# A change to a kernel

A Trainium2 kernel in Tile for eight cores. Each change is traced through the code before it is run; then its result is given, and at the end why.

## The reference

~~~python
import jax, jax.numpy as jnp
from jax import lax
import numpy as np
D_MODEL = 1024
BATCH = 1
SEQ = 1024
DEPTH = 1
CHUNK = 64
N_META = 16
D_MIX = D_MODEL
D_ATTN = D_MIX // 2
HEAD_DIM = 64
N_HEADS = D_ATTN // HEAD_DIM
D_POOL = D_MIX - D_ATTN
POOL_WINDOWS = (2, 4, 8, 16)
N_POOL_GROUPS = len(POOL_WINDOWS)
POOL_GROUP_DIM = D_POOL // N_POOL_GROUPS
D_IN = 3 * D_ATTN + N_HEADS + D_POOL
D_FF = ((8 * D_MODEL + 3 * 256 - 1) // (3 * 256)) * 256
Q_BLOCK = 128
EPS = 1e-6
kernel_name = "hymba_fox_poolformer_block"
def _rmsnorm(x, w):
    x32 = x.astype(jnp.float32)
    y = x32 * lax.rsqrt(jnp.mean(x32 * x32, axis=-1, keepdims=True) + EPS)
    return (y * w.astype(jnp.float32)).astype(x.dtype)
def _forgetting_attention(q, k, v, cum_logf):
    L = q.shape[2]
    scale = HEAD_DIM ** -0.5
    outs = []
    for q0 in range(0, L, Q_BLOCK):
        q1 = min(q0 + Q_BLOCK, L)
        qb = q[:, :, q0:q1]
        kp = k[:, :, :q1]
        vp = v[:, :, :q1]
        s = jnp.einsum("bhqd,bhkd->bhqk", qb, kp).astype(jnp.float32) * scale
        s = s + (cum_logf[:, :, q0:q1, None] - cum_logf[:, :, None, :q1])
        t_idx = jnp.arange(q0, q1)[:, None]
        s_idx = jnp.arange(q1)[None, :]
        s = jnp.where(s_idx <= t_idx, s, -jnp.inf)
        p = jax.nn.softmax(s, axis=-1).astype(v.dtype)
        outs.append(jnp.einsum("bhqk,bhkd->bhqd", p, vp))
    return jnp.concatenate(outs, axis=2)
def _trailing_mean_minus_self(u, window):
    L = u.shape[1]
    cs = jnp.concatenate([jnp.zeros_like(u[:, :1]), jnp.cumsum(u, axis=1)], axis=1)
    t = jnp.arange(L)
    lo = jnp.maximum(t + 1 - window, 0)
    total = cs[:, 1:] - cs[:, lo]
    count = (t + 1 - lo).astype(jnp.float32)[None, :, None]
    return total / count - u
def _layer(h, norm1_w, w_in, b_fgate, q_norm_w, k_norm_w, w_pool, pool_scale,
           w_out, norm2_w, w_gate, w_up, w_down):
    B, L, _ = h.shape
    n1 = _rmsnorm(h, norm1_w)
    proj = n1 @ w_in.astype(h.dtype)
    q, k, v, fg, u = jnp.split(
        proj, [D_ATTN, 2 * D_ATTN, 3 * D_ATTN, 3 * D_ATTN + N_HEADS], axis=-1)
    q = _rmsnorm(q.reshape(B, L, N_HEADS, HEAD_DIM), q_norm_w).transpose(0, 2, 1, 3)
    k = _rmsnorm(k.reshape(B, L, N_HEADS, HEAD_DIM), k_norm_w).transpose(0, 2, 1, 3)
    v = v.reshape(B, L, N_HEADS, HEAD_DIM).transpose(0, 2, 1, 3)
    log_f = jax.nn.log_sigmoid((fg + b_fgate.astype(fg.dtype)).astype(jnp.float32))
    cum_logf = jnp.cumsum(log_f.transpose(0, 2, 1), axis=-1)
    a_out = _forgetting_attention(q, k, v, cum_logf)
    a_out = a_out.transpose(0, 2, 1, 3).reshape(B, L, D_ATTN)
    u32 = u.astype(jnp.float32)
    pooled = jnp.stack(
        [_trailing_mean_minus_self(u32[..., g * POOL_GROUP_DIM:(g + 1) * POOL_GROUP_DIM], w)
         for g, w in enumerate(POOL_WINDOWS)], axis=2).astype(h.dtype)
    p_out = jnp.einsum("blgc,gcd->blgd", pooled, w_pool.astype(h.dtype)).reshape(B, L, D_POOL)
    p_out = p_out * pool_scale.astype(h.dtype)
    mix = jnp.concatenate([a_out, p_out], axis=-1) @ w_out.astype(h.dtype)
    h = h + mix
    n2 = _rmsnorm(h, norm2_w)
    ffn = (jax.nn.silu(n2 @ w_gate.astype(h.dtype)) * (n2 @ w_up.astype(h.dtype))) @ w_down.astype(h.dtype)
    return h + ffn
def setup_float32(seed: int = 0) -> dict:
    key = jax.random.key(0)
    ks = jax.random.split(key, 16)
    x = jax.random.normal(ks[0], (BATCH, SEQ, D_MODEL), jnp.float32)
    meta_tokens = jax.random.normal(ks[1], (N_META, D_MODEL), jnp.float32)
    norm1_w = 1.0 + 0.05 * jax.random.normal(ks[2], (DEPTH, D_MODEL), jnp.float32)
    w_in = jax.random.normal(ks[3], (DEPTH, D_MODEL, D_IN), jnp.float32) * D_MODEL ** -0.5
    w_in = w_in.at[:, :, 3 * D_ATTN:3 * D_ATTN + N_HEADS].multiply(0.1)
    b_fgate = 2.0 + 2.0 * jax.random.uniform(ks[4], (DEPTH, N_HEADS), jnp.float32)
    q_norm_w = 1.0 + 0.05 * jax.random.normal(ks[5], (DEPTH, HEAD_DIM), jnp.float32)
    k_norm_w = 1.0 + 0.05 * jax.random.normal(ks[6], (DEPTH, HEAD_DIM), jnp.float32)
    w_pool = jax.random.normal(ks[7], (DEPTH, N_POOL_GROUPS, POOL_GROUP_DIM, POOL_GROUP_DIM),
                               jnp.float32) * POOL_GROUP_DIM ** -0.5
    pool_scale = 1.0 + 0.1 * jax.random.normal(ks[8], (DEPTH, D_POOL), jnp.float32)
    w_out = jax.random.normal(ks[9], (DEPTH, D_MIX, D_MODEL), jnp.float32) * D_MIX ** -0.5
    norm2_w = 1.0 + 0.05 * jax.random.normal(ks[10], (DEPTH, D_MODEL), jnp.float32)
    w_gate = jax.random.normal(ks[11], (DEPTH, D_MODEL, D_FF), jnp.float32) * D_MODEL ** -0.5
    w_up = jax.random.normal(ks[12], (DEPTH, D_MODEL, D_FF), jnp.float32) * D_MODEL ** -0.5
    w_down = jax.random.normal(ks[13], (DEPTH, D_FF, D_MODEL), jnp.float32) * D_FF ** -0.5
    return {"x": x, "meta_tokens": meta_tokens, "norm1_w": norm1_w, "w_in": w_in,
            "b_fgate": b_fgate, "q_norm_w": q_norm_w, "k_norm_w": k_norm_w,
            "w_pool": w_pool, "pool_scale": pool_scale, "w_out": w_out,
            "norm2_w": norm2_w, "w_gate": w_gate, "w_up": w_up, "w_down": w_down}
def reference_float32(x, meta_tokens, norm1_w, w_in, b_fgate, q_norm_w, k_norm_w, w_pool,
              pool_scale, w_out, norm2_w, w_gate, w_up, w_down):
    B = x.shape[0]
    meta = jnp.broadcast_to(meta_tokens.astype(x.dtype)[None], (B, N_META, D_MODEL))
    h = jnp.concatenate([meta, x], axis=1)
    for layer in range(DEPTH):
        h = _layer(h, norm1_w[layer], w_in[layer], b_fgate[layer], q_norm_w[layer],
                   k_norm_w[layer], w_pool[layer], pool_scale[layer], w_out[layer],
                   norm2_w[layer], w_gate[layer], w_up[layer], w_down[layer])
    return h[:, N_META:]
_drawn_inputs = setup_float32
def setup_float32(seed=0):
    import zlib
    import numpy as np
    out = dict(_drawn_inputs(seed))
    spreads = {}
    factors = {'q_norm_w': 6.835, 'k_norm_w': 6.639}
    for name, (base, spread) in spreads.items():
        noise = np.random.default_rng([zlib.crc32(name.encode()), seed]).standard_normal(out[name].shape)
        drawn = base * np.exp(spread * noise) if base else spread * noise
        out[name] = __import__('jax').numpy.asarray(drawn.astype(out[name].dtype))
    for name, factor in factors.items():
        out[name] = (out[name] * factor).astype(out[name].dtype)
    return out
def setup_inputs():
    return {k: jnp.asarray(v).astype(jnp.bfloat16) for k, v in setup_float32(0).items()}
def reference(**inputs):
    out = reference_float32(**{k: v.astype(jnp.float32) for k, v in inputs.items()})
    return jax.tree.map(lambda v: v.astype(jnp.bfloat16), out)
~~~

## The kernel

This version passes the check below.

~~~python
import numpy as np
import ml_dtypes
from concourse import bass, mybir
from concourse.libnrt import PhysicalAddress, get_dma_mask_from_physical, logical_to_physical_core_id
BF = mybir.dt.bfloat16
F32 = mybir.dt.float32
AF = mybir.ActivationFunctionType
ALU = mybir.AluOpType
AX = mybir.AxisListType.X
EPS = 1e-6
NEG = -1e30
WINDOWS = (2, 4, 8, 16)
NHOLD = 15
def input_shard_spec():
    every = ("core_a", "core_b", "hbm")
    return {"x": (None, every, None), "b_fgate": (None, every), "w_gate": (None, None, "hbm"),
            "w_up": (None, None, "hbm"), "w_down": (None, "hbm", None)}
def _tables():
    ident = np.eye(128, dtype=np.float32)
    k = np.arange(128)[:, None]
    t = np.arange(128)[None, :]
    mask_q = np.where(t > k, NEG, 0.0)
    mask_k = np.where(k > t, NEG, 0.0)
    cst = np.concatenate([ident, mask_q, mask_k], 1).astype(ml_dtypes.bfloat16)
    bands = []
    for r in range(8):
        w = WINDOWS[r // 2]
        a0 = np.where((k <= t) & (k > t - w), 1.0 / w, 0.0) - ident
        a1 = np.where(k - 128 > t - w, 1.0 / w, 0.0)
        bands.append(np.concatenate([a0, a1], 1))
    band = np.stack(bands).astype(ml_dtypes.bfloat16)
    tri = np.where(k <= t, 0.0, -1.0)
    f = np.concatenate([tri, np.ones((128, 128))], 1).astype(np.float32)
    return cst, band, f
def kernel(tc, ins, outs):
    nc = tc.nc
    out = outs[0]
    x = ins["x"][0]
    meta = ins["meta_tokens"]
    w_in = ins["w_in"][0]
    w_pool = ins["w_pool"][0]
    w_out = ins["w_out"][0]
    w_gate = ins["w_gate"][0]
    w_up = ins["w_up"][0]
    w_down = ins["w_down"][0]
    DFF = w_gate.shape[1]
    NF = DFF // 128
    cst_np, band_np, f_np = _tables()
    t_cst = nc.inline_tensor(cst_np)
    t_band = nc.inline_tensor(band_np)
    t_f = nc.inline_tensor(f_np)
    SYNC = mybir.DependencyInfo(mybir.DependencyClass.Sync, mybir.DependencyReason.DATA)
    with tc.sbuf_pool(name="cst", bufs=1) as cp, \
            tc.sbuf_pool(name="wts", bufs=1) as wp, \
            tc.sbuf_pool(name="work", bufs=2) as sp, \
            tc.psum_pool(name="ps", bufs=2) as pp:
        def T(shape, dt, name):
            return cp.tile(shape, dt, name=name)
        def PS(shape, dt, tag):
            return pp.tile(shape, dt, name="ps" + tag, tag=tag, bufs={"A": 5, "S": 3}[tag])
        rP = T([64, 8, 128], BF, "rP")
        rT = T([128, 4, 128], BF, "rT")
        hxo = T([128, 1024], BF, "hxo")
        hxp = T([128, 1024], BF, "hxp")
        rso = T([128, 1], F32, "rso")
        rsp = T([128, 1], F32, "rsp")
        cst = T([128, 384], BF, "cst")
        band = T([128, 256], BF, "band")
        ftab = T([128, 256], F32, "ftab")
        ident = cst[:, 0:128]
        eps = T([128, 1], F32, "eps")
        one = T([128, 1], F32, "one")
        xo = T([128, 1024], BF, "xo")
        xm = T([16, 1024], BF, "xm")
        w1 = T([128, 8, 257], BF, "w1")
        prn = T([1, 1024], BF, "prn")
        onr = T([1, 128], BF, "onr")
        n2r = T([128, 1024], BF, "n2r")
        prm = T([6, 128], BF, "prm")
        prb = T([128, 6], BF, "prb")
        prf = T([128, 6], F32, "prf")
        bfv = T([128, 1], BF, "bfv")
        bfl = T([128, 1], F32, "bfl")
        wk = T([128, 1], F32, "wk")
        wpl = T([64, 8, 128], BF, "wpl")
        qk = T([128, 9, 2, 128], BF, "qk")
        vu = T([128, 9, 3, 64], BF, "vu")
        mp = [T([128, 128], BF, f"mp{j}") for j in range(3)]
        zm = T([128, 9], F32, "zm")
        lf = T([128, 9], F32, "lf")
        incl = T([128, 9], F32, "incl")
        zero9 = T([128, 9], F32, "zero9")
        kT = T([128, 9, 128], BF, "kT")
        qT = T([128, 8, 128], BF, "qT")
        aT = T([64, 8, 128], BF, "aT")
        poT = T([64, 8, 128], BF, "poT")
        r0 = T([16, 1], F32, "r0")
        rown = T([128, 1], F32, "rown")
        woP = wp.tile([128, 4, 1024], BF, name="woP")
        woA = wp.tile([128, 4, 1024], BF, name="woA")
        ep_cm = tc.sbuf_pool(name="early", bufs=1)
        ep = ep_cm.__enter__()
        xTa = [ep.tile([128, 8, 512], BF, name=f"xTa{h}") for h in range(2)]
        cc_cm = tc.collective(replica_groups=[list(range(8))],
                              shared_outs=[e[:] for e in xTa] + [rP[:], rT[:], hxp[:], rsp[:]], sems=5)
        with cc_cm as cc, tc.manual_schedule():
            nc.scalar.preload_act_table_set("natural_log_exp_and_others")
            def loadw(eng, pid, n, c0):
                return eng.dma_start(out=w1[:, :, n * 64:n * 64 + 64],
                                     in_=w_in[:, bass.ds(pid * 64 + c0, 64)].rearrange("(k p) n -> p k n", p=128))
            nc.sync.dma_start(out=xo[:], in_=x[:, :])
            nc.gpsimd.dma_start(out=cst[:], in_=t_cst[:, :])
            nc.scalar.dma_start(out=prn[:], in_=ins["norm1_w"][0:1, :])
            nc.gpsimd.dma_start(out=xm[:], in_=meta[:, :])
            nc.vector.memset(prm[:], 0.0)
            nc.vector.memset(onr[:], 1.0)
            pid_s = nc.sync.partition_id()
            for n, c0 in enumerate((0, 512, 1024, 1544)):
                loadw(nc.sync, pid_s, n, c0)
            nc.sync.dma_start(out=w1[:, :, 256:257],
                              in_=w_in[:, bass.ds(pid_s + 1536, 1)].rearrange("(k p) n -> p k n", p=128))
            nc.gpsimd.dma_start(out=bfv[:], in_=ins["b_fgate"][0:1, 0:1].to_broadcast([128, 1]))
            nc.gpsimd.dma_start(out=prm[0:4, :], in_=ins["pool_scale"][0].rearrange("(k p) -> k p", p=128))
            nc.gpsimd.dma_start(out=prm[4:5, 0:64], in_=ins["q_norm_w"][0:1, :])
            nc.gpsimd.dma_start(out=prm[5:6, 0:64], in_=ins["k_norm_w"][0:1, :])
            xT0 = ep.tile([128, 8, 128], BF, name="xT0")
            nc.vector.memset(xT0[:], 0.0)
            nc.vector.memset(eps[:], EPS)
            nc.vector.memset(one[:], 1.0)
            nc.vector.memset(zero9[:], 0.0)
            nc.vector.memset(wk[:], 1.0)
            nc.vector.memset(qk[:], 0.0)
            nc.vector.memset(qk[:, :, 0, 64:66], 1.0)
            nc.vector.memset(qk[:, :, 1, 96:97], -1.0)
            nc.vector.memset(qk[:, :, 0, 67:68], 1.0)
            nc.vector.memset(qk[0:112, 0, 1, 67:68], NEG)
            nc.vector.memset(vu[:, :, 1, :], 1.0)
            for m_ in mp:
                nc.vector.memset(m_[:], 0.0)
            bulk = []
            def load(dst, src):
                d = nc.sync.dma_start(out=dst, in_=src)
                prev = bulk[-3] if len(bulk) >= 3 else xsend
                tc.add_manual_dep(d.ins, prev.ins.name, SYNC, reason="pace")
                bulk.append(d)
                return d
            FC = [(c, min(512, DFF - c)) for c in range(0, DFF, 512)]
            wgu = [wp.tile([128, 2, 8, n], BF, name=f"wgu{c}") for c, n in FC]
            wdn = wp.tile([128, NF, 1024], BF, name="wdn")
            todo = []
            for h in range(2):
                s = slice(2 * h, 2 * h + 2)
                todo.append((woP[:, s, :], w_out[512 + 256 * h:768 + 256 * h].rearrange("(g d) n -> d g n", d=128)))
            wA = w_out[0:512].rearrange("(p a) n -> p a n", a=4)
            for h in range(2):
                todo.append((woA[:, :, h * 512:h * 512 + 512], wA[:, :, h * 512:h * 512 + 512]))
            wd = w_down.rearrange("(f p) n -> p f n", p=128)
            for (c, n), wt in zip(FC, wgu):
                for h, w in ((0, w_gate), (1, w_up)):
                    for kk in (0, 4):
                        todo.append((wt[:, h, kk:kk + 4, 0:n],
                                     w[kk * 128:kk * 128 + 512, c:c + n].rearrange("(k p) n -> p k n", p=128)))
            for f in range(0, NF, 3):
                todo.append((wdn[:, f:min(f + 3, NF), :], wd[:, f:min(f + 3, NF), :]))
            def invroot(dst, ss, n):
                lnx = sp.tile([n, 1], F32, name="lnx", bufs=2)
                nc.scalar.activation(lnx[:], ss, AF.Ln, bias=eps[0:n, :], scale=1.0 / 1024)
                nc.scalar.activation(dst, lnx[:], AF.Exp, scale=-0.5)
            def warm(n):
                ps = PS([128, 384], F32, "A")
                for _ in range(n):
                    nc.tensor.matmul(ps[:], lhsT=ident, rhs=cst[:], start=True, stop=True)
            n1b = []
            for h in range(2):
                n1b.append(PS([128, 512], F32, "A"))
                nc.tensor.matmul(n1b[h][:], lhsT=onr[:], rhs=prn[:, h * 512:h * 512 + 512], start=True, stop=True)
            warm(3)
            ssx = sp.tile([128, 2], F32, name="ssx", bufs=1)
            jka = ep.tile([128, 512], BF, name="jka")
            jkv = ep.tile([128, 512], BF, name="jkv")
            nc.scalar.activation(jka[:], xo[:, 0:512], AF.Square, accum_out=ssx[:, 0:1])
            nc.vector.scalar_tensor_tensor(jkv[:], xo[:, 512:1024], 1.0, xo[:, 512:1024], ALU.mult, ALU.mult,
                                           accum_out=ssx[:, 1:2])
            sst = sp.tile([128, 1], F32, name="sst", bufs=1)
            nc.vector.tensor_tensor(sst[:], ssx[:, 0:1], ssx[:, 1:2], ALU.add)
            invroot(rown[:], sst[:], 128)
            jkm = ep.tile([16, 1024], BF, name="jkm")
            ssm = sp.tile([16, 1], F32, name="ssm", bufs=1)
            nc.scalar.activation(jkm[:], xm[:], AF.Square, accum_out=ssm[:])
            xn = ep.tile([128, 1024], BF, name="xn")
            xTo = ep.tile([128, 8, 128], BF, name="xTo")
            for h in range(2):
                c = slice(h * 512, h * 512 + 512)
                nc.vector.scalar_tensor_tensor(xn[:, c], xo[:, c], rown[:, 0:1], n1b[h][:], ALU.mult, ALU.mult)
            for h in range(2):
                pt = PS([128, 4, 128], BF, "S")
                for k in range(4):
                    nc.tensor.transpose(pt[:, k, :], xn[:, (4 * h + k) * 128:(4 * h + k + 1) * 128], ident)
                xsend = (nc.vector.tensor_copy if h else nc.scalar.copy)(xTo[:, 4 * h:4 * h + 4, :], pt[:])
                inc = cc.remote_dma_broadcast_einops(xTa[h][:], xTo[:, 4 * h:4 * h + 4, :].rearrange("p k t -> p (k t)"),
                                                     remote_sem=cc.sems[h], repeat="R p f -> S p R f")
            for h in range(2):
                cc.wait_inc(cc.sems[h], inc, acquire=[xTa[h][:]])
            invroot(r0[:], ssm[:], 16)
            warm(5)
            xmn = ep.tile([16, 1024], BF, name="xmn")
            for h in range(2):
                c = slice(h * 512, h * 512 + 512)
                nc.vector.scalar_tensor_tensor(xmn[:, c], xm[:, c], r0[:, 0:1], n1b[h][0:16, :], ALU.mult, ALU.mult)
            pt = PS([128, 8, 16], BF, "S")
            for k in range(8):
                nc.tensor.transpose(pt[:, k, :], xmn[:, k * 128:(k + 1) * 128], ident[0:16, 0:16])
            nc.vector.tensor_copy(xT0[:, :, 112:128], pt[:])
            nc.gpsimd.dma_start(out=ftab[:], in_=t_f[:, :])
            pid_g = nc.gpsimd.partition_id()
            nc.gpsimd.dma_start(out=band[:], in_=t_band[bass.ds(pid_g, 1), :, :].rearrange("o p f -> p (o f)"))
            nc.gpsimd.dma_start(out=n2r[:], in_=ins["norm2_w"][0:1, :].to_broadcast([128, 1024]))
            nc.gpsimd.dma_start(out=wpl[:], in_=w_pool.rearrange("g (h c) d -> c (g h) d", c=64))
            def params():
                pr = PS([128, 6], BF, "S")
                nc.tensor.transpose(pr[:], prm[:], ident[0:6, 0:6])
                nc.vector.tensor_copy(prb[:], pr[:])
                nc.vector.tensor_copy(prf[:], pr[:])
                nc.vector.scalar_tensor_tensor(wk[0:64, :], prf[0:64, 4:5], 0.125, prf[0:64, 5:6], ALU.mult, ALU.mult)
            pps = {}
            pf = ep.tile([128, 9, 257], F32, name="pf")
            def half(b, h):
                if h == 0:
                    pps[b] = PS([128, 257], F32, "A")
                for k in range(4):
                    lhsT = xT0[:, 4 * h + k, :] if b == 0 else xTa[h][:, b - 1, k * 128:k * 128 + 128]
                    nc.tensor.matmul(pps[b][:], lhsT=lhsT, rhs=w1[:, 4 * h + k, :],
                                     start=(h == 0 and k == 0), stop=(h == 1 and k == 3))
            def project(b):
                half(b, 1)
                nc.scalar.copy(pf[:, b, :], pps[b][:])
                nc.gpsimd.tensor_copy(vu[:, b, 0:3:2, :], pf[:, b, 128:256].rearrange("p (a c) -> p a c", a=2))
            npair = {}
            def norm1(b0, b1):
                n = b1 - b0
                pqk = pf[:, b0:b1, 0:128].rearrange("p b (a c) -> p b a c", a=2)
                sq = ep.tile([128, n, 2, 64], F32, name="sq", tag="sq", bufs=2)
                nc.vector.tensor_tensor(sq[:], pqk, pqk, ALU.mult)
                ss = sp.tile([128, n, 2], F32, name="ssqk", tag="ssqk", bufs=3)
                nc.vector.reduce_sum(ss[:], sq[:], AX)
                npair[b0] = ss
            def norm2(b0, b1):
                n = b1 - b0
                ln = sp.tile([128, n, 2], F32, name="lnqk", tag="lnqk", bufs=3)
                nc.scalar.activation(ln[:], npair[b0][:], AF.Ln, bias=eps[:], scale=1.0 / 64)
                rs = sp.tile([128, n, 2], F32, name="rsqk", tag="rsqk", bufs=3)
                nc.scalar.activation(rs[:], ln[:], AF.Exp, scale=-0.5)
                npair[b0] = rs
            def norm3(b0, b1):
                n = b1 - b0
                pqk = pf[:, b0:b1, 0:128].rearrange("p b (a c) -> p b a c", a=2)
                (nc.gpsimd if b0 >= 5 else nc.vector).tensor_tensor(qk[:, b0:b1, :, 0:64], pqk,
                                        npair[b0][:].unsqueeze(3).to_broadcast([128, n, 2, 64]), ALU.mult)
            def gate0(b0, b1):
                n = b1 - b0
                s = slice(b0, b1)
                fg = pf[:, s, 256:257].rearrange("p b o -> p (b o)")
                az = sp.tile([128, n], F32, name="az", bufs=1)
                nc.scalar.activation(az[:], fg, AF.Abs, bias=bfl[:, 0:1])
                e = sp.tile([128, n], F32, name="e", bufs=1)
                nc.scalar.activation(e[:], az[:], AF.Exp, scale=-1.0)
                l1 = sp.tile([128, n], F32, name="l1", tag="l1", bufs=2)
                nc.scalar.activation(l1[:], e[:], AF.Ln, bias=one[:])
                nc.vector.tensor_scalar(zm[:, s], fg, bfl[:, 0:1], 0.0, ALU.add, ALU.min)
                npair["l", b0] = l1
            def gate1(b0, b1):
                s = slice(b0, b1)
                nc.vector.tensor_tensor(lf[:, s], zm[:, s], npair["l", b0][:], ALU.subtract)
                nc.vector.tensor_tensor_scan(incl[:, s], lf[:, s], zero9[:, s],
                                             0.0 if b0 == 0 else incl[:, b0 - 1:b0], ALU.add, ALU.add)
            def gate2(b0, b1):
                s = slice(b0, b1)
                pc = PS([128, b1 - b0], F32, "S")
                nc.tensor.matmul(pc[:], lhsT=ftab[:, 0:128], rhs=lf[:, s], start=True, stop=False)
                nc.tensor.matmul(pc[:], lhsT=ftab[:, 128:256], rhs=incl[:, s], start=False, stop=True)
                hi = qk[:, s, 1, 64:65].rearrange("p b o -> p (b o)")
                lo = qk[:, s, 1, 65:66].rearrange("p b o -> p (b o)")
                nc.vector.tensor_scalar(hi, pc[:], -1.0, None, ALU.mult)
                nc.vector.scalar_tensor_tensor(lo, pc[:], -1.0, hi, ALU.mult, ALU.subtract)
            def flipk(b0, b1):
                pk = PS([128, b1 - b0, 128], BF, "S")
                for j in range(b1 - b0):
                    nc.tensor.transpose(pk[:, j, :], qk[:, b0 + j, 1, :], ident)
                nc.vector.tensor_scalar(kT[:, b0:b1, :], pk[:], wk[:, 0:1], None, ALU.mult)
            def flipq(q0, q1):
                pq = PS([128, q1 - q0, 128], BF, "S")
                for j in range(q1 - q0):
                    nc.tensor.transpose(pq[:, j, :], qk[:, q0 + j + 1, 0, :], ident)
                nc.scalar.copy(qT[:, q0:q1, :], pq[:])
            kTf = kT[:].rearrange("p b t -> p (b t)")
            def rowmax(i):
                end = 128 * (i + 2)
                diag = 128 * (i + 1)
                cuts = list(range(112, end, 512)) + [end]
                m = mp[2 if i == 3 else i % 2]
                mxp = sp.tile([128, 4], F32, name="mxp", bufs=2)
                for j in range(len(cuts) - 1):
                    a, e = cuts[j], cuts[j + 1]
                    s = PS([128, 512], F32, "A")
                    d0 = max(a, diag)
                    nc.tensor.matmul(s[:, 0:e - a], lhsT=qT[:, i, :], rhs=kTf[:, a:e],
                                     start=True, stop=d0 >= e)
                    if d0 < e:
                        nc.tensor.matmul(s[:, d0 - a:e - a], lhsT=ident, rhs=cst[:, 128 + d0 - diag:128 + e - diag],
                                         start=False, stop=True)
                    if len(cuts) == 2:
                        nc.vector.reduce_max(m[:, 96:97], s[:, 0:e - a], AX)
                    else:
                        nc.vector.reduce_max(mxp[:, j:j + 1], s[:, 0:e - a], AX)
                if len(cuts) > 2:
                    nc.vector.reduce_max(m[:, 96:97], mxp[:, 0:len(cuts) - 1], AX)
            def flipm(i):
                pm = PS([128, 128], BF, "S")
                nc.tensor.transpose(pm[:], mp[2 if i == 3 else i % 2][:], ident)
                nc.vector.tensor_copy(qT[96:97, i, :], pm[96:97, :])
            pTs, pvs, rcs = {}, {}, {}
            def probs(i):
                pT = sp.tile([128, 9, 128], BF, name="pT", bufs=3)
                pTs[i] = pT
                for g in range(0, i + 2, 4):
                    n = min(4, i + 2 - g)
                    s = PS([128, 4, 128], F32, "A")
                    for j in range(n):
                        d = g + j == i + 1
                        nc.tensor.matmul(s[:, j, :], lhsT=kT[:, g + j, :], rhs=qT[:, i, :],
                                         start=True, stop=not d)
                        if d:
                            nc.tensor.matmul(s[:, j, :], lhsT=ident, rhs=cst[:, 256:384],
                                             start=False, stop=True)
                    nc.scalar.activation(pT[:, g:g + n, :], s[:, 0:n, :], AF.Exp)
            def values(i):
                pT = pTs[i]
                pv = PS([128, 128], F32, "S")
                pvs[i] = pv
                for b in range(i + 2):
                    nc.tensor.matmul(pv[:], lhsT=vu[:, b, 0:2, :].rearrange("p a c -> p (a c)"), rhs=pT[:, b, :],
                                     start=(b == 0), stop=(b == i + 1))
                ls = sp.tile([64, 128], F32, name="ls", bufs=2)
                nc.scalar.activation(ls[:], pv[64:128, :], AF.Ln)
                rc = sp.tile([64, 128], F32, name="rc", bufs=2)
                nc.scalar.activation(rc[:], ls[:], AF.Exp, scale=-1.0)
                rcs[i] = rc
            def divide(i):
                return nc.vector.tensor_tensor(aT[:, i, :], pvs[i][0:64, :], rcs[i][:], ALU.mult)
            def pooled(i0):
                ps = PS([64, 4, 128], F32, "A")
                for j in range(4):
                    i = i0 + j
                    nc.tensor.matmul(ps[:, j, :], lhsT=vu[:, i + 1, 2, :], rhs=band[:, 0:128], start=True, stop=False)
                    nc.tensor.matmul(ps[:, j, :], lhsT=vu[:, i, 2, :], rhs=band[:, 128:256], start=False, stop=True)
                nc.scalar.copy(poT[:, i0:i0 + 4, :], ps[:])
            nc.gpsimd.tensor_copy(bfl[:], bfv[:])
            warm(2)
            half(0, 0)
            params()
            project(0)
            nc.vector.memset(pf[0:112, 0, 256:257], 1e4)
            warm(3)
            for b in range(1, 6):
                half(b, 0)
            norm1(0, 1)
            norm2(0, 1)
            norm3(0, 1)
            project(1)
            project(2)
            norm1(1, 3)
            project(3)
            project(4)
            norm2(1, 3)
            gate0(0, 5)
            norm1(3, 5)
            project(5)
            norm3(1, 3)
            norm2(3, 5)
            gate1(0, 5)
            half(6, 0)
            project(6)
            norm3(3, 5)
            half(7, 0)
            project(7)
            gate2(0, 5)
            half(8, 0)
            project(8)
            norm1(5, 7)
            flipk(0, 5)
            norm2(5, 7)
            flipq(0, 4)
            norm3(5, 7)
            norm1(7, 9)
            gate0(5, 9)
            norm2(7, 9)
            norm3(7, 9)
            gate1(5, 9)
            for t_ in todo[:NHOLD]:
                load(*t_)
            rowmax(0)
            gate2(5, 9)
            rowmax(1)
            flipm(0)
            flipk(5, 9)
            rowmax(2)
            flipq(4, 8)
            pooled(0)
            ep_cm.__exit__(None, None, None)
            flipm(1)
            probs(0)
            rowmax(7)
            flipm(2)
            probs(1)
            values(0)
            pooled(4)
            inc = cc.remote_dma_broadcast_einops(rP[:], poT[:].rearrange("p s t -> p (s t)"), remote_sem=cc.sems[2],
                                                 rearrange="R p (S t) -> S p R t")
            cc.wait_inc(cc.sems[2], inc, acquire=[rP[:]])
            probs(2)
            flipm(7)
            rowmax(6)
            divide(0)
            values(1)
            probs(7)
            flipm(6)
            rowmax(5)
            divide(1)
            values(2)
            probs(6)
            values(7)
            flipm(5)
            rowmax(4)
            divide(2)
            divide(7)
            probs(5)
            values(6)
            flipm(4)
            rowmax(3)
            divide(6)
            probs(4)
            values(5)
            flipm(3)
            divide(5)
            pp_ = PS([128, 4, 128], F32, "S")
            for g in range(4):
                for h in range(2):
                    nc.tensor.matmul(pp_[:, g, :], lhsT=wpl[:, 2 * g + h, :], rhs=rP[:, 2 * g + h, :],
                                     start=(h == 0), stop=(h == 1))
            pcT = T([128, 4, 128], BF, "pcT")
            nc.vector.tensor_tensor(pcT[:], pp_[:], prb[:, 0:4].unsqueeze(2).to_broadcast([128, 4, 128]), ALU.mult)
            probs(3)
            values(4)
            divide(4)
            values(3)
            last_div = divide(3)
            hp = [PS([128, 256], F32, "A") for _ in range(4)]
            for q in range(4):
                c = slice(q * 256, q * 256 + 256)
                nc.tensor.matmul(hp[q][:], lhsT=ident, rhs=xo[:, c], start=True, stop=False)
                for g in range(4):
                    nc.tensor.matmul(hp[q][:], lhsT=pcT[:, g, :], rhs=woP[:, g, c], start=False, stop=False)
            inc = cc.remote_dma_broadcast_einops(rT[:], aT[:].rearrange("p s t -> p (s t)"), remote_sem=cc.sems[3],
                                                 rearrange="R (b a) (S t) -> S (R b) a t", sizes={"a": 4})
            cc.wait_inc(cc.sems[3], inc, acquire=[rT[:]])
            for n_, t_ in enumerate(todo[NHOLD:]):
                d = load(*t_)
                if n_ == 0:
                    tc.add_manual_dep(d.ins, last_div.ins.name, SYNC, reason="after the exchange")
            lp_cm = tc.sbuf_pool(name="late", bufs=1, reuse_waits="tile")
            lp = lp_cm.__enter__()
            for q in range(4):
                for a in range(4):
                    nc.tensor.matmul(hp[q][:], lhsT=rT[:, a, :],
                                     rhs=woA[:, a, q * 256:q * 256 + 256], start=False, stop=(a == 3))
            hb = lp.tile([128, 1024], BF, name="hb")
            hs = lp.tile([128, 1024], F32, name="hs")
            hT = hxo[:].rearrange("p (k t) -> p k t", k=8)
            ss2 = lp.tile([128, 4], F32, name="ss2")
            for q in range(4):
                c = slice(q * 256, q * 256 + 256)
                nc.vector.tensor_tensor(hb[:, c], hp[q][:], n2r[:, c], ALU.mult)
                pt = PS([128, 2, 128], BF, "S")
                for k in range(2):
                    nc.tensor.transpose(pt[:, k, :], hb[:, (q * 2 + k) * 128:(q * 2 + k + 1) * 128], ident)
                nc.scalar.copy(hT[:, q * 2:q * 2 + 2, :], pt[:])
            for q in range(4):
                jk2 = lp.tile([128, 256], BF, name="jk2", bufs=1)
                nc.scalar.activation(jk2[:], hp[q][:], AF.Square, accum_out=ss2[:, q:q + 1])
            ss3 = lp.tile([128, 1], F32, name="ss3")
            nc.vector.reduce_sum(ss3[:], ss2[:], AX)
            ln2 = lp.tile([128, 1], F32, name="ln2")
            nc.scalar.activation(ln2[:], ss3[:], AF.Ln, bias=eps[:], scale=1.0 / 1024)
            last_exp = nc.scalar.activation(rso[:], ln2[:], AF.Exp, scale=-0.5)
            silu_set = nc.scalar.preload_act_table_set("silu_and_others")
            tc.add_manual_dep(silu_set.ins, last_exp.ins.name, SYNC, reason="set change")
            for arm in tc.SwitchCoreId([mybir.EngineType.Pool], n=512):
                rank = arm.logical % 8
                phys = logical_to_physical_core_id(arm.logical - rank + (rank ^ 1), arm.node_id_4, trn_type="TRN2")
                pa = PhysicalAddress.from_phys(phys)
                me = int(arm) % 128
                mask = get_dma_mask_from_physical(me, phys)
                for dst, src in ((hxp, hxo), (rsp, rso)):
                    cc.remote_dma(dst[:], src[:], remote_sem=cc.sems[4], pid=pa.pnc, routing_id=pa.rid,
                                  dma_engine_mask=mask)
                back = bin(get_dma_mask_from_physical(phys % 128, me)).count("1")
                cc.wait_inc(cc.sems[4], 2 * back, acquire=[hxp[:], rsp[:]])
            acT = lp.tile([128, NF, 256], BF, name="acT")
            OC = [(c, 256) for c in range(0, 1024, 256)]
            ev = [lp.tile([128, 8, n], BF, name=f"ev{c}") for c, n in OC]
            pin = [lp.tile([128, n], BF, name=f"pin{c}") for c, n in OC]
            pout = [lp.tile([128, n], BF, name=f"pout{c}") for c, n in OC]
            rsB = [lp.tile([128, 128], F32, name=f"rsB{b}") for b in range(2)]
            def spread(blk):
                dg = lp.tile([128, 128], F32, name="dg", bufs=1)
                nc.vector.tensor_scalar(dg[:], ident, (rso, rsp)[blk][:, 0:1], None, ALU.mult)
                pr = PS([128, 128], F32, "S")
                nc.tensor.matmul(pr[:], lhsT=ftab[:, 128:256], rhs=dg[:], start=True, stop=True)
                nc.scalar.copy(rsB[blk][:], pr[:])
            def gateup(f, n, blk):
                hx = (hxo, hxp)[blk]
                ps = PS([128, 2, 2, 128], F32, "A")
                for h in range(2):
                    for i in range(n):
                        c = (f + i) * 128
                        for k in range(8):
                            nc.tensor.matmul(ps[:, h, i, :], lhsT=wgu[c // 512][:, h, k, c % 512:c % 512 + 128],
                                             rhs=hx[:, k * 128:k * 128 + 128], start=(k == 0), stop=(k == 7))
                return ps
            def gated(f, n, blk, ps):
                rb = rsB[blk][:].unsqueeze(1).to_broadcast([128, n, 128])
                g = lp.tile([128, 2, 128], F32, name="g", bufs=2)
                nc.vector.tensor_tensor(g[:, 0:n, :], ps[:, 0, 0:n, :], rb, ALU.mult)
                nc.scalar.activation(g[:, 0:n, :], g[:, 0:n, :], AF.Silu)
                u = lp.tile([128, 2, 128], F32, name="u", bufs=2)
                nc.vector.tensor_tensor(u[:, 0:n, :], ps[:, 1, 0:n, :], rb, ALU.mult)
                nc.gpsimd.tensor_tensor(acT[:, f:f + n, blk * 128:blk * 128 + 128], u[:, 0:n, :], g[:, 0:n, :], ALU.mult)
            FP = [(f, min(2, NF - f)) for f in range(0, NF, 2)]
            units = [(*p, 0) for p in FP[:3]] + [(*p, 1) for p in FP] + [(*p, 0) for p in FP[3:]]
            held = []
            for n_, u_ in enumerate(units):
                held.append((*u_, gateup(*u_)))
                if n_ == 0:
                    for q in range(4):
                        nc.vector.tensor_copy(hs[:, q * 256:q * 256 + 256], hp[q][:])
                    continue
                if n_ in (1, 3):
                    spread(u_[2])
                while held:
                    gated(*held.pop(0))
                if 1 < n_ < 6:
                    nc.vector.memset(ev[n_ - 2][:], 0.0)
        with tc.collective(replica_groups=[list(range(8))],
                           shared_outs=[e[:] for e in ev] + [p[:] for p in pin], sems=8) as c2, \
                tc.manual_schedule():
            c2.wait_entry_barrier(synchronizes=[e[:] for e in ev])
            def arms():
                for arm in tc.SwitchCoreId([mybir.EngineType.Pool], n=512):
                    rank = arm.logical % 8
                    base = arm.logical - rank
                    me = int(arm) % 128
                    def to(r):
                        phys = logical_to_physical_core_id(base + r, arm.node_id_4, trn_type="TRN2")
                        pa = PhysicalAddress.from_phys(phys)
                        back = bin(get_dma_mask_from_physical(phys % 128, me)).count("1")
                        return dict(pid=pa.pnc, routing_id=pa.rid,
                                    dma_engine_mask=get_dma_mask_from_physical(me, phys)), back
                    yield rank, to
            def down(c, blk):
                c0, n = OC[c]
                po = PS([128, n], F32, "A")
                for f in range(NF):
                    nc.tensor.matmul(po[:], lhsT=acT[:, f, blk * 128:blk * 128 + 128],
                                     rhs=wdn[:, f, c0:c0 + n], start=(f == 0), stop=(f == NF - 1))
                return po
            def share(c):
                po = down(c, 1)
                nc.scalar.copy(pout[c][:], po[:])
                for rank, to in arms():
                    kw, back = to(rank ^ 1)
                    c2.remote_dma(pin[c][:], pout[c][:], remote_sem=c2.sems[4 + c], **kw)
                    c2.wait_inc(c2.sems[4 + c], back, acquire=[pin[c][:]])
            def gather(c):
                cs = slice(OC[c][0], sum(OC[c]))
                po = down(c, 0)
                nc.vector.tensor_tensor(hs[:, cs], hs[:, cs], pin[c][:], ALU.add)
                nc.vector.tensor_tensor(ev[c][:, 0, :], po[:], hs[:, cs], ALU.add)
                for rank, to in arms():
                    if rank == 0:
                        c2.wait_inc(c2.sems[c], 3 * 16 + 4 * 8, acquire=[ev[c][:]])
                    else:
                        kw, back = to(0)
                        c2.remote_dma(ev[c][:, rank], ev[c][:, 0], remote_sem=c2.sems[c], **kw)
                nc.sync.dma_start(out=out[0, :, cs].rearrange("(r p) f -> p r f", p=128), in_=ev[c][:])
            share(0)
            share(1)
            gather(0)
            share(2)
            gather(1)
            share(3)
            gather(2)
            gather(3)
            lp_cm.__exit__(None, None, None)
~~~

## The check

Each version is built for the chip and then run in the instruction-level simulator with its race detector on. The run must end, and the outputs must be finite and agree with the reference within bounds. A version can fail by a data race, a semaphore race, a deadlock, NaN or inf, wrong values, a read of memory that it has not written, or a refusal by the build. The simulator fills memory that was never written with NaN and refuses most reads of bytes that still belong to an earlier tile. Tile gives a tile its slot at its first write; tiles of one tag take their slots in the order in which the code first writes them, while other ready work may be reordered; a deadlock over slots is found when the kernel is built.

## Change 1, to the kernel above

~~~diff
--- before.py
+++ after.py
@@ -14,7 +14,7 @@
 def input_shard_spec():
     every = ("core_a", "core_b", "hbm")
     return {"x": (None, every, None), "b_fgate": (None, every), "w_gate": (None, None, "hbm"),
-            "w_up": (None, None, "hbm"), "w_down": (None, "hbm", None)}
+            "w_up": (None, None, "hbm"), "w_down": (None, None, "hbm")}
 def _tables():
     ident = np.eye(128, dtype=np.float32)
     k = np.arange(128)[:, None]
@@ -31,7 +31,10 @@
     band = np.stack(bands).astype(ml_dtypes.bfloat16)
     tri = np.where(k <= t, 0.0, -1.0)
     f = np.concatenate([tri, np.ones((128, 128))], 1).astype(np.float32)
-    return cst, band, f
+    half = np.zeros((8, 128, 2), np.float32)
+    half[0::2, :, 0] = 1.0
+    half[1::2, :, 1] = 1.0
+    return cst, band, f, half
 def kernel(tc, ins, outs):
     nc = tc.nc
     out = outs[0]
@@ -45,10 +48,11 @@
     w_down = ins["w_down"][0]
     DFF = w_gate.shape[1]
     NF = DFF // 128
-    cst_np, band_np, f_np = _tables()
+    cst_np, band_np, f_np, half_np = _tables()
     t_cst = nc.inline_tensor(cst_np)
     t_band = nc.inline_tensor(band_np)
     t_f = nc.inline_tensor(f_np)
+    t_half = nc.inline_tensor(half_np)
     SYNC = mybir.DependencyInfo(mybir.DependencyClass.Sync, mybir.DependencyReason.DATA)
     with tc.sbuf_pool(name="cst", bufs=1) as cp, \
             tc.sbuf_pool(name="wts", bufs=1) as wp, \
@@ -64,6 +68,9 @@
         hxp = T([128, 1024], BF, "hxp")
         rso = T([128, 1], F32, "rso")
         rsp = T([128, 1], F32, "rsp")
+        acp = T([128, NF, 256], BF, "acp")
+        hsp = T([128, 512], F32, "hsp")
+        sel = T([128, 2], F32, "sel")
         cst = T([128, 384], BF, "cst")
         band = T([128, 256], BF, "band")
         ftab = T([128, 256], F32, "ftab")
@@ -102,7 +109,7 @@
         ep = ep_cm.__enter__()
         xTa = [ep.tile([128, 8, 512], BF, name=f"xTa{h}") for h in range(2)]
         cc_cm = tc.collective(replica_groups=[list(range(8))],
-                              shared_outs=[e[:] for e in xTa] + [rP[:], rT[:], hxp[:], rsp[:]], sems=5)
+                              shared_outs=[e[:] for e in xTa] + [rP[:], rT[:], hxp[:], rsp[:], acp[:], hsp[:]], sems=7)
         with cc_cm as cc, tc.manual_schedule():
             nc.scalar.preload_act_table_set("natural_log_exp_and_others")
             def loadw(eng, pid, n, c0):
@@ -146,7 +153,7 @@
                 return d
             FC = [(c, min(512, DFF - c)) for c in range(0, DFF, 512)]
             wgu = [wp.tile([128, 2, 8, n], BF, name=f"wgu{c}") for c, n in FC]
-            wdn = wp.tile([128, NF, 1024], BF, name="wdn")
+            wdn = wp.tile([128, 2, NF, 512], BF, name="wdn")
             todo = []
             for h in range(2):
                 s = slice(2 * h, 2 * h + 2)
@@ -154,14 +161,17 @@
             wA = w_out[0:512].rearrange("(p a) n -> p a n", a=4)
             for h in range(2):
                 todo.append((woA[:, :, h * 512:h * 512 + 512], wA[:, :, h * 512:h * 512 + 512]))
-            wd = w_down.rearrange("(f p) n -> p f n", p=128)
             for (c, n), wt in zip(FC, wgu):
                 for h, w in ((0, w_gate), (1, w_up)):
                     for kk in (0, 4):
                         todo.append((wt[:, h, kk:kk + 4, 0:n],
                                      w[kk * 128:kk * 128 + 512, c:c + n].rearrange("(k p) n -> p k n", p=128)))
-            for f in range(0, NF, 3):
-                todo.append((wdn[:, f:min(f + 3, NF), :], wd[:, f:min(f + 3, NF), :]))
+            mine = (pid_s % 2) * (NF * 128)
+            for h, r0_ in ((0, mine), (1, NF * 128 - mine)):
+                for f in range(0, NF, 4):
+                    n = min(4, NF - f)
+                    todo.append((wdn[:, h, f:f + n, :],
+                                 w_down[bass.ds(r0_ + f * 128, n * 128), :].rearrange("(f p) n -> p f n", p=128)))
             def invroot(dst, ss, n):
                 lnx = sp.tile([n, 1], F32, name="lnx", bufs=2)
                 nc.scalar.activation(lnx[:], ss, AF.Ln, bias=eps[0:n, :], scale=1.0 / 1024)
@@ -214,6 +224,7 @@
             nc.gpsimd.dma_start(out=ftab[:], in_=t_f[:, :])
             pid_g = nc.gpsimd.partition_id()
             nc.gpsimd.dma_start(out=band[:], in_=t_band[bass.ds(pid_g, 1), :, :].rearrange("o p f -> p (o f)"))
+            nc.gpsimd.dma_start(out=sel[:], in_=t_half[bass.ds(pid_g, 1), :, :].rearrange("o p f -> p (o f)"))
             nc.gpsimd.dma_start(out=n2r[:], in_=ins["norm2_w"][0:1, :].to_broadcast([128, 1024]))
             nc.gpsimd.dma_start(out=wpl[:], in_=w_pool.rearrange("g (h c) d -> c (g h) d", c=64))
             def params():
@@ -494,22 +505,31 @@
             last_exp = nc.scalar.activation(rso[:], ln2[:], AF.Exp, scale=-0.5)
             silu_set = nc.scalar.preload_act_table_set("silu_and_others")
             tc.add_manual_dep(silu_set.ins, last_exp.ins.name, SYNC, reason="set change")
-            for arm in tc.SwitchCoreId([mybir.EngineType.Pool], n=512):
-                rank = arm.logical % 8
-                phys = logical_to_physical_core_id(arm.logical - rank + (rank ^ 1), arm.node_id_4, trn_type="TRN2")
-                pa = PhysicalAddress.from_phys(phys)
-                me = int(arm) % 128
-                mask = get_dma_mask_from_physical(me, phys)
-                for dst, src in ((hxp, hxo), (rsp, rso)):
-                    cc.remote_dma(dst[:], src[:], remote_sem=cc.sems[4], pid=pa.pnc, routing_id=pa.rid,
-                                  dma_engine_mask=mask)
-                back = bin(get_dma_mask_from_physical(phys % 128, me)).count("1")
-                cc.wait_inc(cc.sems[4], 2 * back, acquire=[hxp[:], rsp[:]])
+            def arms():
+                for arm in tc.SwitchCoreId([mybir.EngineType.Pool], n=512):
+                    rank = arm.logical % 8
+                    base = arm.logical - rank
+                    me = int(arm) % 128
+                    def to(r):
+                        phys = logical_to_physical_core_id(base + r, arm.node_id_4, trn_type="TRN2")
+                        pa = PhysicalAddress.from_phys(phys)
+                        back = bin(get_dma_mask_from_physical(phys % 128, me)).count("1")
+                        return dict(pid=pa.pnc, routing_id=pa.rid,
+                                    dma_engine_mask=get_dma_mask_from_physical(me, phys)), back
+                    yield rank, to
+            def swap(sem, pairs, total=0, acquire=()):
+                for rank, to in arms():
+                    kw, back = to(rank ^ 1)
+                    for dst, src in pairs:
+                        cc.remote_dma(dst, src, remote_sem=cc.sems[sem], **kw)
+                    if total:
+                        cc.wait_inc(cc.sems[sem], total * back, acquire=list(acquire))
+            swap(4, ((hxp[:], hxo[:]), (rsp[:], rso[:])), 2, (hxp[:], rsp[:]))
             acT = lp.tile([128, NF, 256], BF, name="acT")
             OC = [(c, 256) for c in range(0, 1024, 256)]
-            ev = [lp.tile([128, 8, n], BF, name=f"ev{c}") for c, n in OC]
-            pin = [lp.tile([128, n], BF, name=f"pin{c}") for c, n in OC]
-            pout = [lp.tile([128, n], BF, name=f"pout{c}") for c, n in OC]
+            ev = [lp.tile([128, 8, 256], BF, name=f"ev{e}") for e in range(4)]
+            hown = lp.tile([128, 512], F32, name="hown")
+            hoth = lp.tile([128, 512], F32, name="hoth")
             rsB = [lp.tile([128, 128], F32, name=f"rsB{b}") for b in range(2)]
             def spread(blk):
                 dg = lp.tile([128, 128], F32, name="dg", bufs=1)
@@ -534,9 +554,9 @@
                 nc.scalar.activation(g[:, 0:n, :], g[:, 0:n, :], AF.Silu)
                 u = lp.tile([128, 2, 128], F32, name="u", bufs=2)
                 nc.vector.tensor_tensor(u[:, 0:n, :], ps[:, 1, 0:n, :], rb, ALU.mult)
-                nc.gpsimd.tensor_tensor(acT[:, f:f + n, blk * 128:blk * 128 + 128], u[:, 0:n, :], g[:, 0:n, :], ALU.mult)
+                nc.vector.tensor_tensor(acT[:, f:f + n, blk * 128:blk * 128 + 128], u[:, 0:n, :], g[:, 0:n, :], ALU.mult)
             FP = [(f, min(2, NF - f)) for f in range(0, NF, 2)]
-            units = [(*p, 0) for p in FP[:3]] + [(*p, 1) for p in FP] + [(*p, 0) for p in FP[3:]]
+            units = [(*p, b) for b, ps_ in ((0, FP[:3]), (1, FP), (0, FP[3:])) for p in ps_]
             held = []
             for n_, u_ in enumerate(units):
                 held.append((*u_, gateup(*u_)))
@@ -548,56 +568,52 @@
                     spread(u_[2])
                 while held:
                     gated(*held.pop(0))
+                if n_ == 2:
+                    for d, a, b in ((hown, 0, 1), (hoth, 1, 0)):
+                        t = [lp.tile([128, 512], F32, name=f"t{k}", bufs=2) for k in range(2)]
+                        nc.scalar.activation(t[0][:], hs[:, 0:512], AF.Copy, scale=sel[:, a:a + 1])
+                        nc.scalar.activation(t[1][:], hs[:, 512:1024], AF.Copy, scale=sel[:, b:b + 1])
+                        nc.gpsimd.tensor_tensor(d[:], t[0][:], t[1][:], ALU.add)
+                    swap(5, ((hsp[:], hoth[:]),), 1, (hsp[:],))
                 if 1 < n_ < 6:
                     nc.vector.memset(ev[n_ - 2][:], 0.0)
-        with tc.collective(replica_groups=[list(range(8))],
-                           shared_outs=[e[:] for e in ev] + [p[:] for p in pin], sems=8) as c2, \
+                if n_ == 5:
+                    swap(6, ((acp[:, 0:6, :].rearrange("p f t -> p (f t)"), acT[:, 0:6, :].rearrange("p f t -> p (f t)")),))
+            swap(6, ((acp[:, 6:NF, :].rearrange("p f t -> p (f t)"), acT[:, 6:NF, :].rearrange("p f t -> p (f t)")),),
+                 2, (acp[:],))
+            pos = {}
+            def down(e, h):
+                blk, cq = divmod(e, 2)
+                if h == 0:
+                    pos[e] = PS([128, 256], F32, "A")
+                for f in range(NF):
+                    nc.tensor.matmul(pos[e][:], lhsT=(acT, acp)[h][:, f, blk * 128:blk * 128 + 128],
+                                     rhs=wdn[:, h, f, cq * 256:cq * 256 + 256],
+                                     start=(h == 0 and f == 0), stop=(h == 1 and f == NF - 1))
+            for e in range(3):
+                down(e, 0)
+        with tc.collective(replica_groups=[list(range(8))], shared_outs=[e[:] for e in ev], sems=4) as c2, \
                 tc.manual_schedule():
             c2.wait_entry_barrier(synchronizes=[e[:] for e in ev])
-            def arms():
-                for arm in tc.SwitchCoreId([mybir.EngineType.Pool], n=512):
-                    rank = arm.logical % 8
-                    base = arm.logical - rank
-                    me = int(arm) % 128
-                    def to(r):
-                        phys = logical_to_physical_core_id(base + r, arm.node_id_4, trn_type="TRN2")
-                        pa = PhysicalAddress.from_phys(phys)
-                        back = bin(get_dma_mask_from_physical(phys % 128, me)).count("1")
-                        return dict(pid=pa.pnc, routing_id=pa.rid,
-                                    dma_engine_mask=get_dma_mask_from_physical(me, phys)), back
-                    yield rank, to
-            def down(c, blk):
-                c0, n = OC[c]
-                po = PS([128, n], F32, "A")
-                for f in range(NF):
-                    nc.tensor.matmul(po[:], lhsT=acT[:, f, blk * 128:blk * 128 + 128],
-                                     rhs=wdn[:, f, c0:c0 + n], start=(f == 0), stop=(f == NF - 1))
-                return po
-            def share(c):
-                po = down(c, 1)
-                nc.scalar.copy(pout[c][:], po[:])
-                for rank, to in arms():
-                    kw, back = to(rank ^ 1)
-                    c2.remote_dma(pin[c][:], pout[c][:], remote_sem=c2.sems[4 + c], **kw)
-                    c2.wait_inc(c2.sems[4 + c], back, acquire=[pin[c][:]])
-            def gather(c):
-                cs = slice(OC[c][0], sum(OC[c]))
-                po = down(c, 0)
-                nc.vector.tensor_tensor(hs[:, cs], hs[:, cs], pin[c][:], ALU.add)
-                nc.vector.tensor_tensor(ev[c][:, 0, :], po[:], hs[:, cs], ALU.add)
+            outv = out[0].rearrange("(a s p) f -> p a s f", a=4, s=2)
+            def gather(e):
+                blk, cq = divmod(e, 2)
+                down(e, 1)
+                res = (hown, hsp)[blk]
+                nc.vector.tensor_tensor(ev[e][:, 0, :], pos[e][:], res[:, cq * 256:cq * 256 + 256], ALU.add)
                 for rank, to in arms():
                     if rank == 0:
-                        c2.wait_inc(c2.sems[c], 3 * 16 + 4 * 8, acquire=[ev[c][:]])
+                        c2.wait_inc(c2.sems[e], 3 * 16 + 4 * 8, acquire=[ev[e][:]])
                     else:
                         kw, back = to(0)
-                        c2.remote_dma(ev[c][:, rank], ev[c][:, 0], remote_sem=c2.sems[c], **kw)
-                nc.sync.dma_start(out=out[0, :, cs].rearrange("(r p) f -> p r f", p=128), in_=ev[c][:])
-            share(0)
-            share(1)
+                        c2.remote_dma(ev[e][:, rank], ev[e][:, 0], remote_sem=c2.sems[e], **kw)
+                slots = ev[e][:].rearrange("p (a s) f -> p a s f", s=2)
+                for s, eng in ((0, nc.sync), (1, nc.scalar)):
+                    c0 = s * 512 + cq * 256
+                    eng.dma_start(out=outv[:, :, s ^ blk, c0:c0 + 256], in_=slots[:, :, s, :])
             gather(0)
-            share(2)
             gather(1)
-            share(3)
+            down(3, 0)
             gather(2)
             gather(3)
             lp_cm.__exit__(None, None, None)
~~~

### Trace

1. The diff, hunk by hunk.
 - `input_shard_spec`: `w_down` goes from a row shard over "hbm" to a column shard.
 - `_tables`: new `half` [8,128,2], inlined as `t_half`.
 - `cst` pool: new `acp` [128,NF,256] BF, `hsp` [128,512] F32, `sel` [128,2] F32. The first collective gets two more shared outs and `sems=7`.
 - `wdn` becomes [128,2,NF,512], loaded by `mine`-dependent rows.
 - `sel` is loaded on the gpsimd queue.
 - The pair exchange becomes `arms`/`swap` on sem 4. Sem 5 carries `hsp`, sem 6 carries `acp`.
 - `pin`/`pout` go; `hown`, `hoth`, `t0`, `t1` come. The final product in `gated` moves from gpsimd to vector.
 - `down`/`gather` are rewritten: `pos` tiles of tag "A", and output by two DMAs per `e`. `share` and its four semaphores go.

2. Shapes. D_FF = (8192+767)//768*256 = 11*256 = 2816. `w_gate` is column-sharded in two, so DFF = 1408 and NF = 11. `w_down` was [1408,1024] and is now [2816,512]. `wdn` holds 2*11*512 = 11264 elements, as 11*1024 did.

3. Do the `wdn` rows belong to the right half? `mine = (pid_s % 2) * (NF * 128)`: for an even core, h=0 starts at 0 and h=1 at 1408; for an odd core, h=0 starts at 1408 and h=1 at 0. The inner loop gives f=0,4,8 with n=4,4,3; the last row is 1408+8*128+384 = 2816, which is in bounds. So h=0 is the half of D_FF that this core's own `w_gate` covers, and h=1 is the peer's half. `todo` holds 2+2+12 = 16 entries before these, so NHOLD=15 still cuts inside the `wgu` loads. Closed.

4. Space. Growth is 5632+2048+8 in `cst`; in `late` it is 4096 for `hown`/`hoth` and 2*2*2048 = 8192 for `t`, less 4096 for `pin`/`pout`. The `cst` pool comes to about 51 KB, `wts` to 8192+8192+45056+22528 = 83968, `work` to about 10 KB, `late` to about 47 KB. That is about 192 KB against the roughly 208 KiB the Trainium skill's SBUF page calls usable. Closed.

5. PSUM slots. Tag "A" has 5. `down(0..2,0)` opens three. `hp` was released by the copies to `hs` at `n_ == 0`, as before. `down(3,0)` opens a fourth after `gather(1)`. At most four accumulators are open, each in its own bank, each with one `start` (`h == 0 and f == 0`). No slot cycle appears.

6. Operands. `nc.scalar.activation(..., AF.Copy, scale=sel[:, a:a + 1])` takes a [128,1] pointer scale, and the ScalarE page puts copy in every table set. `nc.gpsimd.tensor_tensor(d[:], t[0][:], t[1][:], ALU.add)` touches SBUF only. The vector product in `gated` has both inputs starting at partition 0. `sel` is written by its gpsimd DMA long before `n_ == 2`. All closed.

7. Residual halves. Even rank: `sel` = (1,0), so `hown` = hs[0:512] and `hoth` = hs[512:1024]. Odd rank: `hown` = hs[512:1024], `hoth` = hs[0:512]. `hsp` receives the peer's `hoth`, which is the peer's tokens in the columns this core owns. Hence `(hown, hsp)[blk]` makes blk 0 this core's tokens and blk 1 the peer's tokens. The output agrees: `outv[:, :, s ^ blk, c0:c0 + 256]` with `c0 = s * 512 + cq * 256` stores sender s, blk 1 at the peer's token rows. Closed.

8. Is `acp` sent whole? Units 0 to 2 are blk 0, f=0,2,4; units 3 to 8 are blk 1, f=0..10; units 9 to 11 are blk 0, f=6,8,10. At `n_ == 5` units 0 to 5 are done, so f 0 to 5 is written for both blocks before the first send. The second send covers 6:11 after the loop. Sem 6 waits for `2 * back`, two sends' worth, with `acquire` on all of `acp`. A single wait for the total leaves no partial threshold for the other send to meet. Closed.

9. Which tokens does each column block of `acp` hold? `gateup` uses `hx = (hxo, hxp)[blk]`, and `gated` writes `acT[:, f:f + n, blk * 128:blk * 128 + 128]`. On core c, `acT` block 0 holds c's tokens and block 1 the tokens of c^1. The send copies `acT[:, 0:6, :]` to `acp[:, 0:6, :]` without exchanging blocks. On core 0, therefore, `acp` block 0 holds core 1's own tokens and block 1 holds core 0's tokens, both with the other D_FF half.

10. How is it read? `lhsT=(acT, acp)[h][:, f, blk * 128:blk * 128 + 128]` uses the same `blk` for both. Core 0, e=0: blk 0, cq 0. With h=0, f=0..10 it adds core 0's tokens times `wdn[:, 0, f, 0:256]`. With h=1, f=0..10 it adds core 1's tokens times `wdn[:, 1, f, 0:256]` into the same `pos[0]`. Row t then sums the first D_FF half of token t of core 0 with the second half of token t of core 1. At e=2 (blk 1) the mix is reversed.

11. Does anything undo this? Does `rsB` or `units` swap blocks on odd cores? `units` carries the literals 0, 1, 0 on every core, and `rsB[blk]` follows `(rso, rsp)[blk]`. `sel` touches only `hs`. The receiving address is the plain `acp` slice. The `s ^ blk` in the output sorts whole results and cannot separate two terms summed in one accumulator. The suspicion stands: every output row has one of its two FFN halves from the wrong token, an error of the order of the FFN term, with finite values.

12. Remaining places. Each `ev[e]` slot is zeroed before the second collective, and rank 0 waits `3 * 16 + 4 * 8` on its own `c2.sems[e]`, four semaphores for four `e`. `swap(5)` sends `hoth` once and waits `1 * back`, before `gather(2)` reads `hsp`. Both output DMAs only read `ev[e]`, at disjoint slots, and write disjoint output rows or columns. No earlier stop is visible.

13. Forecast: the build and the run should end with no race or unwritten read visible. The certain fault, on every schedule, is the block index of `acp` in `down`, which pairs the wrong tokens' activations. The output should be finite and outside the bounds.

Verdict before the run: it gives wrong values (chance of passing: 3 in 100).

### Result

The version gave wrong values.

~~~text
AssertionError: relative error 4.021615e-01 > 2e-2
assert 0.40216151845011827 < 0.02
~~~

## Trying a fix

Steps 9 to 11 found this fault: `acp` block 0 holds the peer's own tokens, yet `down` reads `acT` and `acp` with the same `blk`. Half of each FFN sum belongs to another token, which fits the finite relative error 0.40216 against 2e-2. The `acp` read has to take block `blk ^ h`.

~~~diff
--- before.py
+++ after.py
@@ -588,5 +588,5 @@
                     pos[e] = PS([128, 256], F32, "A")
                 for f in range(NF):
-                    nc.tensor.matmul(pos[e][:], lhsT=(acT, acp)[h][:, f, blk * 128:blk * 128 + 128],
+                    nc.tensor.matmul(pos[e][:], lhsT=(acT, acp)[h][:, f, (blk ^ h) * 128:(blk ^ h) * 128 + 128],
                                      rhs=wdn[:, h, f, cq * 256:cq * 256 + 256],
                                      start=(h == 0 and f == 0), stop=(h == 1 and f == NF - 1))
~~~

With `blk ^ h`, the h=0 read of `acT` is unchanged and the h=1 read takes block 1 of `acp` for this core's tokens and block 0 for the peer's. Both FFN halves then belong to one token, matching `hown`, `hsp` and the output rows. Counts, slots and space stay as they were, and the failed run ended without a race. The remaining risk is a second wrong value hidden under the large error, such as in the residual halves or row shards. Chance of passing: 92 in 100.

The patched version passed the check.

The run confirms the block index as the fault and shows no second one; the patched version was not run on a chip. The patch cures the fault: each accumulator now joins the two FFN halves of one token. It gives up no overlap and no part of the change, and adds no order.

## Why change 1 failed

The deciding rule comes from the code: own and peer are relative to the core, so a block index keeps its number but changes its meaning when a buffer crosses to the partner.

Before the change `acT` never crossed. `share` computed block 1, sent that product from `pout` to the partner's `pin`, and `gather` added it to block 0 there, so the index was flipped once.

The fault is arithmetic, so a chip would compute the same wrong sums (not run).

The trace in hindsight. The forecast was right, with the right cause. Steps 9 and 10 decided it, and step 11 checked that `units`, `rsB` and `s ^ blk` do not undo it.

Recounted: D_FF 2816, NF 11, 16 entries before the `wdn` loads, 5632+2048+8 of `cst` growth, and units 0 to 5 covering f 0 to 5 of both blocks all hold.

The failing run reached the comparison and the patched version passed it, so the doubts over space, PSUM slots, operand legality and semaphores in steps 4, 5, 6, 8 and 12 stopped neither. The pass also bears out the row shards of step 3 and the residual halves of step 7. Step 4 rested on approximate totals.

To carry over. When partner cores swap buffers whose blocks are indexed own and peer, follow one token's rows from sender to receiver and check that the index is flipped exactly once before the two halves are summed.
